# A change to a kernel

A Trainium2 kernel in raw Bass. Each change is traced through the code before it is run; then its result is given, and at the end why.

## The inputs

From the reference program:

~~~python
D_MODEL = 1024
BATCH = 1
SEQ = 256
DEPTH = 2
MIX_WIDTH = D_MODEL
N_MIX_GROUPS = 4
GROUP_WIDTH = MIX_WIDTH // N_MIX_GROUPS
HEAD_DIM = 64
N_HEADS_G = GROUP_WIDTH // HEAD_DIM
NORM_EPS = 1e-6
NEG_INF = -1e30
ROPE_THETA = 500000.0
ROPE_DIMS = HEAD_DIM // 4
RET_THETA = 10000.0
RET_CHUNK = 128
MOBA_BLOCK = 256
MOBA_TOPK = 3
SSM_D_INNER = GROUP_WIDTH
SSM_HEADDIM = 64
SSM_HEADS = SSM_D_INNER // SSM_HEADDIM
SSM_NGROUPS = 2
SSM_D_STATE = 128
SSM_CONV = 4
SSM_CHUNK = 256
SSM_CONV_CH = SSM_D_INNER + 2 * SSM_NGROUPS * SSM_D_STATE
NSA_CMP_BLOCK = 32
NSA_CMP_STRIDE = 16
NSA_CMP_HIDDEN = 256
NSA_SLC_BLOCK = 64
NSA_SLC_TOPK = 16
NSA_WINDOW = 512
NSA_FORCE_BONUS = 1e6
PEER_HEADS = 8
PEER_NKEYS = 128
PEER_EXPERTS = PEER_NKEYS * PEER_NKEYS
PEER_KEY_DIM = 128
PEER_TOPK = 16
PEER_TOKEN_BLOCK = 128
Q_BLOCK = 128
SEQ_MULTIPLE = 256
IN_COLS = sum(w for _, w in IN_SPLITS)
kernel_name = 'hybrid_ret_moba_ssd_nsa_peer'
_drawn_inputs = setup_inputs
def setup_inputs(seed: int = 0) -> dict:
    key = jax.random.key(seed)
    k = jax.random.split(key, 23)
    f32 = jnp.float32
    L = DEPTH
    def normal(kk, shape, scale):
        return scale * jax.random.normal(kk, shape, f32)
    def gain(kk, shape):
        return 1.0 + 0.05 * jax.random.normal(kk, shape, f32)
    flat_cmp = NSA_CMP_BLOCK * HEAD_DIM
    dt0 = jnp.exp(jax.random.uniform(k[7], (L, SSM_HEADS), f32, math.log(1e-3), math.log(1e-1)))
    return {
        'x': normal(k[0], (BATCH, SEQ, D_MODEL), 1.0),
        'norm_mix': gain(k[1], (L, D_MODEL)),
        'w_in': normal(k[2], (L, D_MODEL, IN_COLS), D_MODEL ** -0.5),
        'ret_norm': gain(k[3], (L, GROUP_WIDTH)),
        'ssm_conv_w': normal(k[4], (L, SSM_CONV, SSM_CONV_CH), SSM_CONV ** -0.5),
        'ssm_conv_b': normal(k[5], (L, SSM_CONV_CH), 0.02),
        'ssm_dt_bias': dt0 + jnp.log(-jnp.expm1(-dt0)),
        'ssm_a_log': jnp.log(jax.random.uniform(k[8], (L, SSM_HEADS), f32, 1.0, 16.0)),
        'ssm_d': gain(k[9], (L, SSM_HEADS)),
        'ssm_norm': gain(k[10], (L, SSM_D_INNER)),
        'nsa_pe_k': normal(k[11], (L, NSA_CMP_BLOCK, HEAD_DIM), 0.1),
        'nsa_w1_k': normal(k[12], (L, flat_cmp, NSA_CMP_HIDDEN), flat_cmp ** -0.5),
        'nsa_w2_k': normal(k[13], (L, NSA_CMP_HIDDEN, HEAD_DIM), NSA_CMP_HIDDEN ** -0.5),
        'nsa_pe_v': normal(k[14], (L, NSA_CMP_BLOCK, HEAD_DIM), 0.1),
        'nsa_w1_v': normal(k[15], (L, flat_cmp, NSA_CMP_HIDDEN), flat_cmp ** -0.5),
        'nsa_w2_v': normal(k[16], (L, NSA_CMP_HIDDEN, HEAD_DIM), NSA_CMP_HIDDEN ** -0.5),
        'w_out': normal(k[17], (L, MIX_WIDTH, D_MODEL), MIX_WIDTH ** -0.5),
        'norm_ffn': gain(k[18], (L, D_MODEL)),
        'peer_wq': normal(k[19], (L, D_MODEL, PEER_HEADS * 2 * PEER_KEY_DIM), D_MODEL ** -0.5),
        'peer_keys': normal(k[20], (L, PEER_HEADS, 2, PEER_NKEYS, PEER_KEY_DIM), PEER_KEY_DIM ** -0.5),
        'peer_u': normal(k[21], (L, PEER_EXPERTS, D_MODEL), D_MODEL ** -0.5),
        'peer_v': normal(k[22], (L, PEER_EXPERTS, D_MODEL), PEER_HEADS ** -0.5),
        'norm_final': gain(k[6], (D_MODEL,)),
    }
def setup_inputs(seed=0):
    import zlib
    import numpy as np
    out = dict(_drawn_inputs(seed))
    spreads = {}
    factors = {'nsa_pe_k': 4.192}
    for name, (base, spread) in spreads.items():
        noise = np.random.default_rng([zlib.crc32(name.encode()), seed]).standard_normal(out[name].shape)
        drawn = base * np.exp(spread * noise) if base else spread * noise
        out[name] = jnp.asarray(drawn.astype(out[name].dtype))
    for name, factor in factors.items():
        out[name] = (out[name] * factor).astype(out[name].dtype)
    return out
~~~

## The kernel

This version passes the check below. Parts that the changes do not touch are left out, as marked.

~~~python
from contextlib import ExitStack
import numpy as np
import concourse.bass as bass
from concourse import mybir
F32 = mybir.dt.float32
F32R = mybir.dt.float32r
F16 = mybir.dt.float16
U32 = mybir.dt.uint32
ALU = mybir.AluOpType
ACT = mybir.ActivationFunctionType
AX = mybir.AxisListType
P = 128
DEPTH, SEQ, D = 2, 256, 1024
TT = SEQ // P
DC = D // P
# ... lines 16 to 19 left out
CONV = 4
CMP_LEN, CMP_STRIDE = 32, 16
NCMP = (SEQ - CMP_LEN) // CMP_STRIDE + 1
# ... lines 23 to 29 left out
N_XBC, N_PROJ, N_OUT, N_WQ = 3, 18, 4, 8
OUT0 = N_PROJ
WQ0 = OUT0 + N_OUT
PROJ = [0, 1, 2, 3, 4, 5, 6, 11, 12, 13, 14, 15, 16, 17]
SPLIT = PROJ + [OUT0 + k for k in range(N_OUT)] + [WQ0 + k for k in range(N_WQ)]
KEY0 = 2 * (WQ0 + N_WQ)
N_KEYS = 2
U0 = KEY0 + N_KEYS
HK = KEYS // 2
# ... lines 39 to 57 left out
QT_BANK = (0, 1, 4, 5)
# ... lines 59 to 63 left out
CONSTS = {}
# ... lines 65 to 71 left out
PARAMS = {}
# ... lines 73 to 79 left out
def shape_constants():
    c = np.zeros((P, NCONST), np.float32)
    def put(name, a):
        lo, hi = CONSTS[name]
# ... lines 84 to 99 left out
        both = [np.concatenate([co, co], 1), np.concatenate([-si, si], 1)]
# ... lines 101 to 125 left out
class Signals:
    def __init__(self, sem):
        self.s_par = sem("s_par")
        self.landed = [sem(f"landed{i}") for i in range(SLOTS)]
        self.piece_done = sem("piece_done")
        self.mix_hi = sem("mix_hi")
        self.mix_used = sem("mix_used")
        self.mix_lo = sem("mix_lo")
# ... lines 134 to 138 left out
        self.hh_ready = sem("hh_ready")
        self.hl_ready = sem("hl_ready")
        self.sq_ready = sem("sq_ready")
        self.diag_ready = sem("diag_ready")
# ... lines 143 to 145 left out
        self.h_done = sem("h_done")
# ... lines 147 to 168 left out
        self.x_added = sem("x_added")
        self.qt_evac = sem("qt_evac")
        self.key_done = sem("key_done")
        self.key_evac = sem("key_evac")
# ... lines 173 to 176 left out
        self.o_ready = sem("o_ready")
        self.w_done = sem("w_done")
        self.w_used = sem("w_used")
# ... lines 180 to 185 stand in the diff
        def sb(name, shape, dt=F32):
            return ctx.enter_context(nc.sbuf_tensor(name, shape, dt))
# ... lines 188 to 196 left out
        id_in = ctx.enter_context(nc.semaphore("id_in"))
        p_sq = ctx.enter_context(nc.semaphore("p_sq"))
# ... lines 199 to 223 left out
        X = sb("X", [P, TT, D])
        WF = sb("WF", [P, D])
        ring = sb("ring", [P, SLOTS, PIECE])
        HX = sb("HX", [P, 2, DC, SEQ], F32R)
        HH, HL = HX[:, 0, :, :], HX[:, 1, :, :]
        WH = sb("WH", [P, 2, PIECE], F32R)
        WL = sb("WL", [P, 2, PIECE], F32R)
        G = sb("G", [P, KEYS, SEQ])
        CN = sb("CN", [P, NCONST])
        PR = sb("PR", [P, NPARAM])
        ones = sb("ones", [P, P])
        DG = sb("DG", [P, TT, P])
        NS = sb("NS", [P, 16])
        ssum = NS[:, 0:4].rearrange("p (t h) -> p t h", t=TT)
        mean, root, rs, nt = (NS[:, i:i + TT] for i in (4, 6, 8, 10))
# ... lines 239 to 244 left out
        PS = ctx.enter_context(nc.psum_tensor("PS", [P, 8, 512], F32))
        def cn(name, lo=0, hi=None):
            a, b = CONSTS[name]
            return CN[:, a + lo:(b if hi is None else a + hi)]
        def pr(name, lo=0, hi=None):
            a, b = PARAMS[name]
            return PR[:, a + lo:(b if hi is None else a + hi)]
        ident = cn("ident")
        Gf = G[:, :, :].rearrange("p e t -> p (e t)")
        used = [0]
        def region(width):
            lo = used[0]
# ... lines 257 to 260 left out
        XC = region(6 * SEQ).rearrange("p (b n) -> p b n", b=6)
# ... lines 262 to 275 left out
        BL = region(2 * CHUNKS * 32).rearrange("p (s j c) -> p s j c", s=2, j=CHUNKS)
# ... lines 277 to 284 left out
        def small(n):
            lo = _s[0]
            _s[0] += n
            assert _s[0] <= 256
            return SM[:, lo:lo + n]
# ... lines 290 to 299 left out
        rrs_ps, grs_ps = PS[:, 7, 0:8], PS[:, 7, 8:12]
        rvar, rrs, gnt, rroot, groot = (small(8) for _ in range(5))
# ... lines 302 to 307 stand in the diff
        EQ = late(0, 2048).rearrange("p (h k a) -> p h k a", h=HEADS, k=TOPK)
        EQ2 = late(2048, 2048).rearrange("p (h k a) -> p h k a", h=HEADS, k=TOPK)
# ... lines 310 to 328 left out
        GH, GL = HL[:, 0:SLOTS, :], HL[:, SLOTS:2 * SLOTS, :]
        bank = [PS[:, b, :] for b in range(8)]
        def h_part(k, c):
            return bank[H_BANK[k][c // 2]][:, c % 2 * SEQ:(c % 2 + 1) * SEQ]
        with nc.Block() as block:
            @block.sync
            def _(sp):
                for k in range(4):
                    t, h = k // 2, k % 2 * 512
                    sp.dma_start(X[:, t, h:h + 512], x_t[:, t, h:h + 512]).then_inc(x_in[k], 16)
                sp.dma_start(cn("ident"), consts[:, 0:P]).then_inc(id_in, 16)
                for layer in range(DEPTH):
# ... lines 341 to 347 stand in the diff
                            sp.wait_ge(last.vlo_ready, TILES - SLOTS + (s - V0) % SLOTS + 1)
                        sp.dma_start(ring[:, s, :], stream[layer, s]).then_inc(L.landed[s], 16)
                    if layer == 0:
                        sp.dma_start(CN[:, P:NCONST], consts[:, P:NCONST]).then_inc(cn_in, 16)
                        sp.dma_start(WF[:, :], w_last).then_inc(wf_in, 16)
                    with sp.Fori(1, U0 // SLOTS + 1) as r:
                        for s in range(SLOTS):
                            sp.wait_ge(L.piece_done, r * SLOTS + (s - SLOTS + 1))
                            sp.dma_start(ring[:, s, :], stream[layer, r * SLOTS + s]).then_inc(L.landed[s], 16)
                    for n in range(SLOTS * (U0 // SLOTS + 1), U0 + SLOTS):
                        sp.wait_ge(L.piece_done, n - SLOTS + 1)
                        sp.dma_start(ring[:, n % SLOTS, :], stream[layer, n]).then_inc(L.landed[n % SLOTS], 16)
                    with sp.Fori(0, TILES // SLOTS) as r:
                        for s in range(SLOTS):
                            sp.wait_ge(L.lo_ready, r * SLOTS + (s + 1))
                            n = U0 + SLOTS + s
                            sp.dma_start(ring[:, n % SLOTS, :], stream[layer, r * SLOTS + n]).then_inc(L.landed[n % SLOTS], 16)
                    with sp.Fori(0, TILES // SLOTS - 1) as r:
                        for s in range(SLOTS):
                            sp.wait_ge(L.vlo_ready, r * SLOTS + (s + 1))
                            n = V0 + SLOTS + s
                            sp.dma_start(ring[:, n % SLOTS, :], stream[layer, r * SLOTS + n]).then_inc(L.landed[n % SLOTS], 16)
                for t in range(TT):
                    sp.wait_ge(f_out, t + 1)
                    sp.dma_start(out_t[:, t, :], X[:, t, :]).then_inc(stored, 16)
                sp.wait_ge(wf_in, 16)
                sp.wait_ge(stored, 16 * TT)
            @block.gpsimd
            def _(pool):
                for layer in range(DEPTH):
                    L = signals[layer]
                    last = signals[layer - 1]
                    nc.gpsimd.memset(BL[:, :, :, NCMP:32], 0.0).then_inc(padded, 1)
                    nc.gpsimd.memset(HV[:, :, :, :, :], 0.0).then_inc(padded, 1)
                    def low(b, slot, done):
                        nc.gpsimd.tensor_tensor(WL[:, b, :], ring[:, slot, :], WH[:, b, :].bitcast(F32),
                                                ALU.subtract).then_inc(done, 1)
                    pieces = [slot_of(u, k) for u in SPLIT for k in range(2)]
                    for q, n in enumerate(pieces):
                        pool.wait_ge(L.mix_hi, q + 1)
                        if q >= 2:
                            pool.wait_ge(L.piece_done, pieces[q - 2] + 1)
                        elif layer > 0:
# ... lines 391 to 399 stand in the diff
                        low(k % 2, (U0 + k) % SLOTS, L.lo_ready)
                    with pool.Fori(1, TILES // SLOTS) as r:
                        for s in range(SLOTS):
                            pool.wait_ge(L.hi_ready, r * SLOTS + (s + 1))
                            pool.wait_ge(L.piece_done, r * SLOTS + (U0 + s - 1))
                            low(s % 2, (U0 + s) % SLOTS, L.lo_ready)
                    def low_g(s, tile, value):
                        pool.wait_ge(L.gh_ready, value)
                        nc.gpsimd.tensor_tensor(GL[:, s, :], G[:, tile, :], GH[:, s, :].bitcast(F32),
                                                ALU.subtract).then_inc(L.gl_ready, 1)
# ... lines 410 to 417 left out
            def _(pe):
                for layer in range(DEPTH):
                    L = signals[layer]
                    last = signals[layer - 1]
                    def piece(n):
                        pe.wait_ge(L.landed[n % SLOTS], 16 * (n // SLOTS + 1))
                        return ring[:, n % SLOTS, :]
# ... lines 425 to 436 stand in the diff
                    def parts(s):
                        return [W[:, s % 2, :].rearrange("p (c m) -> p c m", c=DC) for W in (WH, WL)]
                    def by_column(u, b, first=0):
                        for k in range(2):
                            q = 2 * SPLIT.index(u) + k
                            o = bank[b][:, k * SEQ:(k + 1) * SEQ]
                            wh, wl = parts(q)
                            pe.wait_ge(L.mix_hi, q + 1)
                            for i, c in enumerate(range(DC)):
                                if first and k == 0:
                                    pe.wait_ge(L.hl_ready, first - 1 + i + 1)
                                nc.tensor.matmul(o, wh[:, c, :], HH[:, c, :], start=(i == 0), stop=False)
                                mm = nc.tensor.matmul(o, wh[:, c, :], HL[:, c, :], start=False, stop=False)
                            mm.then_inc(L.mix_used, 1)
                            pe.wait_ge(L.mix_lo, q + 1)
                            for c in range(DC):
                                mm = nc.tensor.matmul(o, wl[:, c, :], HH[:, c, :], start=False, stop=(c == DC - 1))
                            mm.then_inc(L.piece_done, 1)
                    def by_token(u, b, k):
                        q = 2 * SPLIT.index(u) + k
                        wh, wl = [W[:, q % 2, :].rearrange("p (c m) -> p c m", c=DC // 2) for W in (WH, WL)]
                        def product(h, w, c, t):
                            return nc.tensor.matmul(bank[b][:, t * 256:(t + 1) * 256],
# ... lines 460 to 462 left out
                                                    skip_group_check=True)
                        pe.wait_ge(L.mix_hi, q + 1)
# ... lines 465 to 468 left out
                        mm.then_inc(L.mix_used, 1)
                        pe.wait_ge(L.mix_lo, q + 1)
# ... lines 471 to 473 left out
                        mm.then_inc(L.piece_done, 1)
# ... lines 475 to 524 left out
                        for h in range(NH):
                            pe.wait_ge(L.exp_done, 8 * g + 2 * h + 2)
                            turn([buf[:, h, i * P:(i + 1) * P] for i in range(3)])
# ... lines 528 to 534 stand in the diff
                        k = sets[0]
                        if k >= 2:
                            pe.wait_ge(L.tr_evac, k - 1)
                        for i, (c, t) in enumerate([(c, t) for c in cs for t in range(TT)]):
                            for e in range(2):
                                mm = nc.tensor.matmul(bank[2 + k % 2][HD * e:HD * e + HD, i * P:(i + 1) * P],
                                                      Y[:, t, c:c + HD], ident, start=True, stop=True,
# ... lines 542 to 554 left out
                    def compress(m):
# ... lines 556 to 564 left out
                        mm.then_inc(L.piece_done, 1)
# ... lines 566 to 669 left out
                    def m_turn(k, ready, n):
                        c = M_PAIRS[k][0]
                        pe.wait_ge(ready, n)
                        if k >= 2:
                            pe.wait_ge(L.hl_ready, DC + k - 1)
# ... lines 675 to 680 left out
                    def out_piece(k, h):
                        q = 2 * SPLIT.index(OUT0 + k) + h
                        wh, wl = [W[:, q % 2, :].rearrange("p (c n) -> p c n", c=2) for W in (WH, WL)]
                        c0 = M_PAIRS[k][0]
                        end = k == N_OUT - 1
                        def product(m, w, c, t):
                            return nc.tensor.matmul(bank[OUT_BANK[2 * t + h]], m[:, c0 + c, t * P:(t + 1) * P], w[:, c, :],
                                                    start=(k == 0 and c == 0 and m is HH and w is wh),
                                                    stop=(end and c == 1 and w is wl))
                        def uppers(t):
                            for c in range(2):
                                product(HH, wh, c, t)
                                mm = product(HL, wh, c, t)
                            return mm
                        def lowers(t):
                            product(HH, wl, 0, t)
                            return product(HH, wl, 1, t)
                        pe.wait_ge(L.mix_hi, q + 1)
                        if end and h == 1:
# ... lines 700 to 705 stand in the diff
                            uppers(0)
                            uppers(1).then_inc(L.mix_used, 1)
                            pe.wait_ge(L.mix_lo, q + 1)
                            lowers(0)
                            lowers(1).then_inc(L.piece_done, 1)
# ... lines 711 to 719 left out
                    pe.wait_ge(L.hl_ready, DC + 1)
# ... lines 721 to 724 left out
                    pe.wait_ge(L.hl_ready, DC + 2)
                    out_piece(1, 0)
                    m_turn(3, L.m_ready, 3)
                    out_piece(1, 1)
                    for k in (2, 3):
# ... lines 730 to 757 stand in the diff
                        for t in range(TT):
                            for quad in range(2):
                                if sets_k >= 4:
                                    pe.wait_ge(L.key_evac, sets_k - 3)
                                for i in range(4):
                                    b = quad * 4 + i
                                    mm = nc.tensor.matmul(bank[sets_k % 4][:, i * P:(i + 1) * P],
                                                          QT[:, 8 * kp + b, t * P:(t + 1) * P], w[:, b, :],
                                                          start=True, stop=True)
                                mm.then_inc(L.piece_done if t == TT - 1 and quad == 1 else L.key_done, 1)
                                sets_k += 1
                    def experts_in(s, ready):
                        o = bank[4 + s // 2][:, s % 2 * SEQ:(s % 2 + 1) * SEQ]
                        wh, wl = parts(s)
# ... lines 772 to 779 left out
                        mm.then_inc(L.piece_done, 1)
# ... lines 781 to 787 left out
                    def wide_in(s, ready):
                        wide(bank[WIDE_BANK[s]], *parts(s), (L.hi_ready, ready), (L.lo_ready, ready), L.hi_used)
                    def rounds_wide(lo, hi):
                        with pe.Fori(lo, hi) as r:
# ... lines 792 to 797 stand in the diff
                    pe.wait_ge(L.key_evac, 8)
                    pe.wait_ge(L.rt_ready, 3 * TT)
                    for k in range(3):
                        for t in range(TT):
                            o = bank[k][:, t * P:(t + 1) * P] if k < 2 else w_whole[:, t, :]
                            mm = nc.tensor.transpose(o, RT[:, t, k, :], ident)
# ... lines 804 to 823 left out
                    def experts_out(s, ready, first=False, last=False):
                        wh, wl = WH[:, s % 2, :], WL[:, s % 2, :]
# ... lines 826 to 874 left out
            def _(act):
# ... lines 876 to 882 left out
                for layer in range(DEPTH):
                    L = signals[layer]
                    last = signals[layer - 1]
# ... lines 886 to 890 left out
                    def upper(q):
                        n = slot_of(SPLIT[q // 2], q % 2)
                        act.wait_ge(*arrival(n))
                        if q >= 2:
                            act.wait_ge(L.mix_used, q - 1)
                            act.wait_ge(L.mix_lo, q - 1)
                        elif layer > 0:
                            act.wait_ge(last.hi_used, 2 * TILES - 1 + q)
                            act.wait_ge(last.vlo_ready, TILES - 1 + q)
                        nc.scalar.copy(WH[:, q % 2, :], ring[:, n % SLOTS, :]).then_inc(L.mix_hi, 1)
# ... lines 901 to 942 left out
                    def upper_h(k, weight, c):
                        act.wait_ge(L.h_done, DC // 2 * k + c // 2 + 1)
                        nc.scalar.mul(HH[:, c, :], h_part(k, c), pr(weight, c, c + 1)).then_inc(L.hh_ready, 1)
# ... lines 946 to 1021 left out
                    def taken_m(k):
# ... lines 1023 to 1025 left out
                        if norm_weight is None:
                            nc.scalar.copy(HH[:, c:c + 2, :], src).then_inc(L.hh_ready, 1)
                        else:
                            nc.scalar.mul(HH[:, c, :], src[:, 0, :], pr(norm_weight, 0, 1))
                            nc.scalar.mul(HH[:, c + 1, :], src[:, 1, :], pr(norm_weight, 1, 2)).then_inc(L.hh_ready, 1)
                    first_out = 2 * len(PROJ)
                    first_wq = first_out + 2 * N_OUT
                    taken_m(0)
                    upper(first_out + 1)
                    rough_root(rvar, rroot, L.g_var, g_rs, 1)
                    rough_root(gvar, groot[:, 0:4], L.g_var, g_rs, 2)
                    upper(first_out + 2)
                    taken_m(1)
                    upper(first_out + 3)
                    taken_m(2)
                    upper(first_out + 4)
# ... lines 1042 to 1057 stand in the diff
                        act.wait_ge(*arrival(U0 + k))
                        if k >= 2:
                            act.wait_ge(L.hi_used, k - 1)
                            act.wait_ge(L.lo_ready, k - 1)
                        else:
                            act.wait_ge(L.mix_used, 2 * len(SPLIT) - 1 + k)
                            act.wait_ge(L.mix_lo, 2 * len(SPLIT) - 1 + k)
# ... lines 1065 to 1071 left out
                    def high_v(r, s):
                        q, n = arrival(V0 + s)
                        act.wait_ge(q, r * 16 + n)
                        act.wait_ge(L.hi_used, r * SLOTS + (TILES + s - 1))
                        act.wait_ge(L.vlo_ready, r * SLOTS + (s - 1))
# ... lines 1077 to 1090 stand in the diff
                        nc.scalar.activation(acts, acts, ACT.Gelu).then_inc(L.gelu_done, 1)
                    def rounds_gelu(lo, hi):
                        with act.Fori(lo, hi) as r:
# ... lines 1094 to 1111 left out
                    def gelu_pair(q):
                        act.wait_ge(L.piece_done, U0 + HK + 2 * q + 2)
                        src = bank[4 + q % 2].rearrange("p (e n) -> p e n", e=2)
                        lo = HK + 2 * q
# ... lines 1116 to 1121 left out
                    def keep(g):
# ... lines 1123 to 1125 left out
                        nc.scalar.mul(G[:, n:TILES, 4 * g:4 * g + 4], w[:, n:TILES, :], 1 / W_SCALE).then_inc(L.w_used, 1)
# ... lines 1127 to 1178 left out
            def _(dve):
                nc.vector.memset(ones[:, :], 1.0).then_inc(s_ones, 1)
                n = [0]
                for layer in range(DEPTH):
                    L = signals[layer]
                    last = signals[layer - 1]
                    def step(ins):
                        n[0] += 1
                        ins.then_inc(dve_step, 1)
# ... lines 1188 to 1195 left out
                        step(V.tensor_tensor(t, r, r, ALU.mult))
                        step(V.scalar_tensor_tensor(out=t, in0=t, scalar=-0.5, in1=v, op0=ALU.mult, op1=ALU.mult))
                        return V.scalar_tensor_tensor(out=r, in0=t, scalar=1.5, in1=r, op0=ALU.add, op1=ALU.mult)
# ... lines 1199 to 1228 stand in the diff
                        src = bank[3 - k % 2].rearrange("p (c n) -> p c n", c=2)
                        if norm_weight is None:
                            V.tensor_tensor(HL[:, c:c + 2, :], src, HH[:, c:c + 2, :].bitcast(F32),
                                            ALU.subtract).then_inc(L.hl_ready, 1)
                        else:
                            for i in range(2):
                                ins = V.scalar_tensor_tensor(out=HL[:, c + i, :], in0=src[:, i, :],
                                                             scalar=pr(norm_weight, i, i + 1),
                                                             in1=HH[:, c + i, :].bitcast(F32), op0=ALU.mult,
                                                             op1=ALU.subtract)
                            ins.then_inc(L.hl_ready, 1)
# ... lines 1240 to 1255 left out
                    def masked(buf, first, hs):
                        for h in hs:
                            dve.wait_ge(L.sc_done, first + h + 1)
                            V.tensor_tensor(buf[:, h, :], bank[4 + h % 2][:, 0:384], cn("negq"), ALU.add).then_inc(L.sc_evac, 1)
                    def maxima(g, buf, first):
                        dve.wait_ge(L.sc_evac, first + NH)
# ... lines 1262 to 1270 left out
                    def nsa_factor(g, kind):
                        dve.wait_ge(L.exp_done, 8 * g + 8)
                        step(V.reciprocal(rinv[g], rsum[g]))
                        if kind is not None:
                            step(V.tensor_tensor(rinv[g].rearrange("p (t h) -> p t h", t=TT),
# ... lines 1276 to 1282 stand in the diff
                        step(nc.vector.tensor_copy(iota1, cn("iota", 0, P)))
                    conv = pr("conv_w", 0, 30)
                    step(V.tensor_scalar(conv, conv, 0.5, None, ALU.mult))
                    w = pr("conv_w").rearrange("p (b j) -> p b j", b=6)
                    for u in range(N_XBC):
                        dve.wait_ge(L.piece_done, 2 * u + 2)
                        src = bank[u % 2].rearrange("p (k n) -> p k n", k=2)
                        for k in range(2):
                            b = 2 * u + k
                            ins = V.tensor_scalar(XC[:, b, :], src[:, k, :], w[:, b, CONV - 1:CONV],
                                                  pr("conv_b", b, b + 1), ALU.mult, ALU.add)
                        step(ins)
                        for late in range(1, CONV):
                            for k in range(2):
                                b = 2 * u + k
                                ins = V.scalar_tensor_tensor(out=XC[:, b, late:SEQ], in0=src[:, k, 0:SEQ - late],
# ... lines 1299 to 1302 left out
                            else:
                                ins.then_inc(L.conv_ready, 1)
# ... lines 1305 to 1312 left out
                    for s, pe_name in enumerate(("pe_k", "pe_v")):
                        k2 = K2[:, s, :].rearrange("p (c j e) -> p e j c", e=2, j=CMP_STRIDE // 2)
                        for hi in range(2):
                            src = k2[:, 0, :, hi:hi + NCMP]
                            ins = V.tensor_tensor(BL[:, s, 8 * hi:8 * hi + 8, 0:NCMP], src,
# ... lines 1318 to 1320 left out
                    for u in range(N_XBC):
                        dve.wait_ge(conv_tanh, N_XBC * layer + u + 1)
                        ins = V.scalar_tensor_tensor(out=XC[:, 2 * u:2 * u + 2, :],
# ... lines 1324 to 1471 left out
                    dve.wait_ge(L.piece_done, 2 * WQ0 - 1)
                    add_x(0, 0, OUT_BANK[0])
# ... lines 1474 to 1487 stand in the diff
                    folds, spent = [0], [-FOLD_LEAD]
                    def spend(columns):
# ... lines 1490 to 1494 left out
                    def top16(rows, vals, idxs):
                        n = rows[0].shape[-1]
                        for r, v in zip(rows, vals):
                            ins = V.max(v[:, 0:8], r)
                        step(ins)
                        spend(len(rows) * (n + FIXED_COLUMNS))
                        for r, v, i in zip(rows, vals, idxs):
                            V.max_index(i[:, 0:8], v[:, 0:8], r)
                            ins = V.match_replace(r, v[:, 0:8], r, -3e38)
                            spend(2 * n + 3 * FIXED_COLUMNS)
                        step(ins)
                        for r, v in zip(rows, vals):
                            ins = V.max(v[:, 8:16], r)
                        step(ins)
                        spend(len(rows) * (n + FIXED_COLUMNS))
                        for r, v, i in zip(rows, vals, idxs):
                            ins = V.max_index(i[:, 8:16], v[:, 8:16], r)
                            spend(n + FIXED_COLUMNS)
                        step(ins)
                    for kp in range(N_KEYS):
                        for t in range(TT):
                            dve.wait_ge(L.key_evac, 4 * kp + 2 * t + 2)
# ... lines 1517 to 1568 left out
                    def one_hot(g):
                        for i in range(4):
# ... lines 1571 to 1573 left out
                            parts = PS[:, 2 + t // P, 0:2 * P].rearrange("p (a n) -> p a n", a=2)[:, :, t % P]
                            ins = V.scalar_tensor_tensor(out=O1[slot].rearrange("p (a n) -> p a n", a=2),
# ... lines 1576 to 1587 left out
                    def weigh_pair(q):
                        cut, lo = 4 * first_direct(q), HK + 2 * q
# ... lines 1590 to 1647 left out
    L, k, n = w.shape
    return w.reshape(L, DC, P, n // P, P).transpose(0, 3, 2, 1, 4).reshape(L, n // P, P, PIECE)
def by_token(w):
    L = w.shape[0]
    return w.reshape(L, 2, DC // 2, P, 256).transpose(0, 1, 3, 2, 4).reshape(L, 2, P, PIECE)
def lay_out(inp):
    f = {k: np.asarray(v) for k, v in inp.items()}
    L = DEPTH
# ... lines 1656 to 1686 left out
    def put(name, a):
        lo, hi = PARAMS[name]
# ... lines 1689 to 1704 left out
    last = np.broadcast_to(f["norm_final"].reshape(1, D), (P, D))
# ... lines 1706 to 1719 left out
~~~

## The check

Each version is built for the chip and then run in the instruction-level simulator with its race detector on. The run must end, and the outputs must be finite and agree with the reference within bounds. A version can fail by a data race, a semaphore race, a deadlock, NaN or inf, wrong values, a read of memory that it has not written, or a refusal by the build. The simulator fills memory that was never written with NaN and refuses most reads of bytes that still belong to an earlier tile.

## Change 1, to the kernel above

~~~diff
--- before.py
+++ after.py
@@ -180,6 +180,7 @@
         self.w_mul = sem("w_mul")
         self.pair_done = sem("pair_done")
         self.vlo_ready = sem("vlo_ready")
+        self.ht_scaled = sem("ht_scaled")
 def program(nc, x_t, stream, params, consts, w_last, out_t):
     ctx = ExitStack()
     with ctx:
@@ -302,6 +303,7 @@
         rbase = 64 * SEQ
         def late(lo, width):
             return Gf[:, rbase + lo:rbase + lo + width]
+        HX2 = Gf[:, 48 * SEQ:64 * SEQ].bitcast(F32R).rearrange("p (a c n) -> p a c n", a=2, c=DC)
         QT = late(0, 4096).rearrange("p (b n) -> p b n", b=16)
         S = late(4096, 4096).rearrange("p (t b n) -> p t b n", t=TT, b=16)
         CAND = [late(8192 + 2048 * t, 2048).rearrange("p (h n) -> p h n", h=HEADS) for t in range(TT)]
@@ -341,7 +343,7 @@
                     L = signals[layer]
                     last = signals[layer - 1]
                     if layer > 0:
-                        sp.wait_ge(last.hl_ready, 2 * DC + N_OUT)
+                        sp.wait_ge(last.hl_ready, 3 * DC + N_OUT)
                     sp.dma_start(PR[:, :], params[layer]).then_inc(L.s_par, 16)
                     for s in range(SLOTS):
                         if layer > 0:
@@ -391,9 +393,10 @@
                             pool.wait_ge(last.piece_done, PIECES - 1 + q)
                         if q == 0:
                             pool.wait_ge(L.diag_ready, TT)
-                        if n == 2 * WQ0:
-                            pool.wait_ge(L.diag_ready, 2 * TT)
                         low(q % 2, n % SLOTS, L.mix_lo)
+                    pool.wait_ge(L.piece_done, KEY0)
+                    pool.wait_ge(L.hl_ready, 3 * DC + N_OUT)
+                    nc.gpsimd.tensor_copy(HX[:, 1, :, :], HX2[:, 1, :, :].bitcast(F32)).then_inc(L.hl_ready, 1)
                     for k in range(SLOTS):
                         pool.wait_ge(L.hi_ready, k + 1)
                         pool.wait_ge(L.piece_done, U0 + k - 1 if k >= 2 else KEY0 + k - 1)
@@ -425,12 +428,14 @@
                     def spin(o, n):
                         for _ in range(n):
                             nc.tensor.matmul(o, ones[:, :], ones[:, :], start=True, stop=True)
-                    def h_turn(k):
-                        spin(h_part(k, 0)[:, 0:P], 9 if k else 11)
-                        pe.wait_ge(L.diag_ready, TT * (k + 1))
+                    def raw_turn(c, t):
+                        return nc.tensor.transpose(h_part(1, c)[:, t * P:(t + 1) * P], X[:, t, c * P:(c + 1) * P], ident)
+                    def h_turn():
+                        spin(h_part(0, 0)[:, 0:P], 11)
+                        pe.wait_ge(L.diag_ready, TT)
                         for c in range(DC):
                             for t in range(TT):
-                                o = h_part(k, c)[:, t * P:(t + 1) * P]
+                                o = h_part(0, c)[:, t * P:(t + 1) * P]
                                 mm = nc.tensor.matmul(o, X[:, t, c * P:(c + 1) * P], DG[:, t, :], start=True, stop=True)
                             if c % 2 == 1:
                                 mm.then_inc(L.h_done, 1)
@@ -528,7 +533,7 @@
                     if layer == 0:
                         pe.wait_ge(s_ones, 1)
                         spin(h_part(0, 0)[:, 0:P], 13)
-                    h_turn(0)
+                    h_turn()
                     for n in (0, 1, 2, 3, 4, 5):
                         project(n)
                     def turn_twice(cs):
@@ -700,6 +705,12 @@
                             uppers(0)
                             pe.wait_ge(L.mix_lo, q + 1)
                             lowers(0).then_inc(L.half_done, 1)
+                            pe.wait_ge(L.x_added, 2)
+                            for c in range(DC // 2):
+                                raw_turn(c, 0)
+                                mm = raw_turn(c, 1)
+                                if c % 2 == 1:
+                                    mm.then_inc(L.h_done, 1)
                             uppers(1).then_inc(L.mix_used, 1)
                             lowers(1).then_inc(L.piece_done, 1)
                         else:
@@ -730,28 +741,58 @@
                         pe.wait_ge(L.hl_ready, DC + k + 1)
                         out_piece(k, 0)
                         out_piece(k, 1)
-                    h_turn(1)
+                    pe.wait_ge(L.x_added, 3)
+                    for c in range(DC // 2, DC):
+                        raw_turn(c, 0)
+                    q0 = 2 * SPLIT.index(WQ0)
+                    def first_two(k, c):
+                        pe.wait_ge(L.hl_ready, DC + N_OUT + c + 1)
+                        return nc.tensor.matmul(bank[QT_BANK[k]], parts(q0 + k)[0][:, c, :], HX[:, :, c, :],
+                                                start=(c == 0), stop=False, skip_group_check=True)
+                    pe.wait_ge(L.mix_hi, q0 + 1)
+                    for c in range(3):
+                        first_two(0, c)
                     pe.wait_ge(L.x_added, 4)
-                    def wide(o, wh, wl, hi, lo, used, first=0):
+                    for c in range(DC // 2, DC):
+                        mm = raw_turn(c, 1)
+                        if c % 2 == 1:
+                            mm.then_inc(L.h_done, 1)
+                    pe.wait_ge(L.mix_hi, q0 + 2)
+                    for c in range(3):
+                        first_two(1, c)
+                    for c in range(3, DC):
+                        used = [first_two(k, c) for k in range(2)]
+                    for mm in used:
+                        mm.then_inc(L.mix_used, 1)
+                    def wide_low(o, wl, lo):
+                        pe.wait_ge(*lo)
+                        for c in range(DC):
+                            mm = nc.tensor.matmul(o[:, 0:SEQ], wl[:, c, :], HH[:, c, :], start=False,
+                                                  stop=(c == DC - 1), skip_group_check=True)
+                        mm.then_inc(L.piece_done, 1)
+                    def wide(o, wh, wl, hi, lo, used):
                         pe.wait_ge(*hi)
                         for c in range(DC):
-                            if first:
-                                pe.wait_ge(L.hl_ready, first + c)
                             mm = nc.tensor.matmul(o, wh[:, c, :], HX[:, :, c, :], start=(c == 0), stop=False,
                                                   skip_group_check=True)
                         mm.then_inc(used, 1)
-                        pe.wait_ge(*lo)
-                        for c in range(DC):
-                            mm = nc.tensor.matmul(o[:, 0:SEQ], wl[:, c, :], HH[:, c, :], start=False, stop=(c == DC - 1),
-                                                  skip_group_check=True)
-                        mm.then_inc(L.piece_done, 1)
-                    for k in range(2 * N_WQ):
+                        wide_low(o, wl, lo)
+                    for k in range(2):
+                        wide_low(bank[QT_BANK[k]], parts(q0 + k)[1], (L.mix_lo, q0 + k + 1))
+                    for k in range(2, 2 * N_WQ):
                         if k >= 4:
                             pe.wait_ge(L.qt_evac, k - 3)
-                        q = 2 * SPLIT.index(WQ0) + k
-                        wide(bank[QT_BANK[k % 4]], *parts(q), (L.mix_hi, q + 1), (L.mix_lo, q + 1), L.mix_used,
-                             first=(DC + N_OUT + 1 if k == 0 else 0))
+                        if k == 6:
+                            pe.wait_ge(L.qt_evac, 5)
+                            pe.wait_ge(L.diag_ready, 2 * TT)
+                            nc.tensor.matmul(bank[QT_BANK[0]][:, 0:SEQ], ones[:, :], DG[:, :, :].rearrange("p t n -> p (t n)"),
+                                             start=True, stop=True).then_inc(L.h_done, 1)
+                        if k == 8:
+                            pe.wait_ge(L.ht_scaled, 1)
+                        wide(bank[QT_BANK[k % 4]], *parts(q0 + k), (L.mix_hi, q0 + k + 1), (L.mix_lo, q0 + k + 1),
+                             L.mix_used)
                     pe.wait_ge(L.qt_evac, 2 * N_WQ)
+                    pe.wait_ge(L.hl_ready, 3 * DC + N_OUT)
                     sets_k = 0
                     for kp in range(N_KEYS):
                         w = piece(KEY0 + kp).rearrange("p (b n) -> p b n", b=8)
@@ -792,6 +833,8 @@
                             for s in range(SLOTS):
                                 pe.wait_ge(L.folded, r * SLOTS + (s - 3))
                                 wide_in(s, r * SLOTS + (s + 1))
+                    pe.wait_ge(L.hh_ready, 3 * DC + N_OUT + 1)
+                    pe.wait_ge(L.hl_ready, 3 * DC + N_OUT + 1)
                     for s in range(SLOTS):
                         wide_in(s, s + 1)
                     rounds_wide(1, TURN_ROUND)
@@ -1042,16 +1085,27 @@
                     taken_m(3)
                     for q in range(5, 2 * N_OUT + 1):
                         upper(first_out + q)
+                    for c in range(DC // 2):
+                        upper_h(1, "norm_ffn", c)
+                    upper(first_wq + 1)
+                    for c in range(DC // 2, DC):
+                        upper_h(1, "norm_ffn", c)
                     squares(0, 0, 1)
                     squares(1, 0, 2)
+                    upper(first_wq + 2)
                     squares(0, 1, 3)
                     squares(1, 1, 4)
+                    upper(first_wq + 3)
+                    upper(first_wq + 4)
                     rough_root(mean, root, L.var_ready, L.rs_ready, 2)
-                    upper(first_wq + 1)
-                    for c in range(DC):
-                        upper_h(1, "norm_ffn", c)
-                    for q in range(2, 2 * N_WQ):
+                    def upper_pair(j):
+                        act.wait_ge(L.ht_scaled, j + 2)
+                        for c in (2 * j, 2 * j + 1):
+                            nc.scalar.copy(HX2[:, 0, c, :], h_part(1, c)).then_inc(L.hh_ready, 1)
+                    for q in range(5, 2 * N_WQ):
                         upper(first_wq + q)
+                        if 9 <= q < 9 + DC // 2:
+                            upper_pair(q - 9)
                     def high(b, slot):
                         nc.scalar.copy(WH[:, b, :], ring[:, slot, :]).then_inc(L.hi_ready, 1)
                     def high_k(k):
@@ -1077,14 +1131,16 @@
                         high(s % 2, (U0 + s) % SLOTS)
                     for k in range(2):
                         high_k(k)
+                    act.wait_ge(L.diag_ready, 2 * TT)
                     for k in range(8):
                         kp, t, quad = k // 4, k // 2 % 2, k % 2
                         if k % 4 == 3:
                             act.wait_ge(L.piece_done, KEY0 + kp + 1)
                         else:
                             act.wait_ge(L.key_done, 3 * kp + k % 4 + 1)
-                        nc.scalar.copy(S[:, t, 8 * kp + 4 * quad:8 * kp + 4 * quad + 4, :],
-                                       bank[k % 4].rearrange("p (b n) -> p b n", b=4)).then_inc(L.key_evac, 1)
+                        nc.scalar.mul(S[:, t, 8 * kp + 4 * quad:8 * kp + 4 * quad + 4, :],
+                                      bank[k % 4].rearrange("p (b n) -> p b n", b=4),
+                                      rs[:, t:t + 1]).then_inc(L.key_evac, 1)
                     for k in (2, 3):
                         high_k(k)
                     def gelu_wide(acts):
@@ -1199,30 +1255,33 @@
                     def add_x(t, h, b):
                         V.tensor_tensor(X[:, t, h * 512:h * 512 + 512], X[:, t, h * 512:h * 512 + 512], bank[b],
                                         ALU.add).then_inc(L.x_added, 1)
-                    def norm(k, weight):
-                        if k == 1:
-                            dve.wait_ge(L.sq_ready, 4)
-                        elif layer > 0:
-                            dve.wait_ge(last.sq_ready, 8)
-                        else:
-                            dve.wait_ge(p_sq, 4)
-                            dve.wait_ge(id_in, 16)
+                    def variance(k):
                         V.scalar_tensor_tensor(out=mean, in0=ssum[:, :, 0], scalar=EPS, in1=ssum[:, :, 1], op0=ALU.add,
                                                op1=ALU.add).then_inc(L.var_ready, 1)
                         dve.wait_ge(L.var_ready, k + 1)
+                    def root_and_diagonal(k):
                         dve.wait_ge(L.rs_ready, k + 1)
                         step(V.reciprocal(rs, root))
                         step(newton(mean, rs, nt))
                         for t in range(TT):
                             V.tensor_scalar(DG[:, t, :], ident, rs[:, t:t + 1], None, ALU.mult).then_inc(L.diag_ready, 1)
-                        if k == 0:
-                            dve.wait_ge(L.s_par, 16)
+                    def lower_h(k, weight, c):
+                        if c % 2 == 0:
+                            dve.wait_ge(L.hh_ready, (DC + N_OUT) * k + c + 2)
+                        V.scalar_tensor_tensor(out=HL[:, c, :], in0=h_part(k, c), scalar=pr(weight, c, c + 1),
+                                               in1=HH[:, c, :].bitcast(F32), op0=ALU.mult,
+                                               op1=ALU.subtract).then_inc(L.hl_ready, 1)
+                    def norm_mix():
+                        if layer > 0:
+                            dve.wait_ge(last.sq_ready, 8)
+                        else:
+                            dve.wait_ge(p_sq, 4)
+                            dve.wait_ge(id_in, 16)
+                        variance(0)
+                        root_and_diagonal(0)
+                        dve.wait_ge(L.s_par, 16)
                         for c in range(DC):
-                            if c % 2 == 0:
-                                dve.wait_ge(L.hh_ready, (DC + N_OUT) * k + c + 2)
-                            V.scalar_tensor_tensor(out=HL[:, c, :], in0=h_part(k, c), scalar=pr(weight, c, c + 1),
-                                                   in1=HH[:, c, :].bitcast(F32), op0=ALU.mult,
-                                                   op1=ALU.subtract).then_inc(L.hl_ready, 1)
+                            lower_h(0, "norm_mix", c)
                     def lower_m(k):
                         c, norm_weight = M_PAIRS[k]
                         dve.wait_ge(L.hh_ready, DC + k + 1)
@@ -1276,7 +1335,7 @@
                                                  rinv[g].rearrange("p (t h) -> p t h", t=TT),
                                                  gate.rearrange("p (t k h) -> p t k h", t=TT, k=3)[:, :, kind, :],
                                                  ALU.mult))
-                    norm(0, "norm_mix")
+                    norm_mix()
                     if layer == 0:
                         dve.wait_ge(cn_in, 16)
                         nc.vector.tensor_copy(iota3[:, :, 0:IC], cn("iota").rearrange("p (a b) -> p a b", a=3))
@@ -1474,14 +1533,48 @@
                     add_x(1, 0, OUT_BANK[2])
                     dve.wait_ge(L.half_done, 1)
                     add_x(0, 1, OUT_BANK[1])
+                    for c in range(3):
+                        lower_h(1, "norm_ffn", c)
                     dve.wait_ge(L.piece_done, 2 * WQ0)
                     add_x(1, 1, OUT_BANK[3])
-                    norm(1, "norm_ffn")
+                    for c in range(3, DC):
+                        lower_h(1, "norm_ffn", c)
                     def halves(dst, b):
                         return V.tensor_reduce(dst, bank[b].rearrange("p (a n) -> p n a", a=2), AX.X, ALU.add)
-                    for k in range(2 * N_WQ):
+                    def query(k):
                         dve.wait_ge(L.piece_done, 2 * WQ0 + k + 1)
                         halves(QT[:, k, :], QT_BANK[k % 4]).then_inc(L.qt_evac, 1)
+                    def scale_pair(j):
+                        for c in (2 * j, 2 * j + 1):
+                            ins = V.scalar_tensor_tensor(out=h_part(1, c), in0=h_part(1, c),
+                                                         scalar=pr("norm_ffn", c, c + 1),
+                                                         in1=DG[:, :, :].rearrange("p t n -> p (t n)"), op0=ALU.mult,
+                                                         op1=ALU.mult)
+                        ins.then_inc(L.ht_scaled, 1)
+                    def lower_pair(j):
+                        dve.wait_ge(L.hh_ready, 2 * DC + N_OUT + 2 * j + 2)
+                        for c in (2 * j, 2 * j + 1):
+                            V.tensor_tensor(HX2[:, 1, c, :], h_part(1, c), HX2[:, 0, c, :].bitcast(F32),
+                                            ALU.subtract).then_inc(L.hl_ready, 1)
+                    for k in range(3):
+                        query(k)
+                    dve.wait_ge(L.sq_ready, 4)
+                    variance(1)
+                    query(3)
+                    root_and_diagonal(1)
+                    query(4)
+                    query(5)
+                    dve.wait_ge(L.h_done, DC + 1)
+                    V.tensor_copy(DG[:, :, :].rearrange("p t n -> p (t n)"),
+                                  bank[QT_BANK[0]][:, 0:SEQ]).then_inc(L.ht_scaled, 1)
+                    dve.wait_ge(L.ht_scaled, 1)
+                    for k in range(6, 2 * N_WQ):
+                        query(k)
+                        if k < 6 + DC // 2:
+                            scale_pair(k - 6)
+                        if 9 <= k < 9 + DC // 2:
+                            lower_pair(k - 9)
+                    V.tensor_copy(HX[:, 0, :, :], HX2[:, 0, :, :].bitcast(F32)).then_inc(L.hh_ready, 1)
                     def fold(k):
                         dve.wait_ge(L.piece_done, U0 + k + 1)
                         halves(G[:, k, :], WIDE_BANK[k % 4]).then_inc(L.folded, 1)
~~~

### Trace

1. Hunks in order.
- New semaphore `ht_scaled`.
- New view `HX2`: `Gf[:, 48*SEQ:64*SEQ]` bitcast to F32R, shape [P,2,DC,SEQ].
- SP: the `PR` reload waits for `hl_ready` at 3·DC+N_OUT = 28 instead of 20.
- Pool: the `diag_ready` 2·TT wait is dropped; a copy HX2[:,1] to HL is added.
- PE: `raw_turn` (transposes of X into `h_part(1,c)`), `h_turn` for k=0 only.
- PE `out_piece` end: turns of c=0..3 after `x_added` 2.
- PE WQ phase: remaining turns, `first_two`, `wide_low`, a ones×DG matmul into bank `QT_BANK[0]`, new waits.
- PE: waits `hh_ready` 29 and `hl_ready` 29 before `wide_in`.
- ACT: reordered, `upper_pair` writes HX2[:,0].
- ACT: key evacuation becomes a multiply by `rs[:, t]`.
- DVE: `norm` split; `scale_pair`, `lower_pair`, DG overwrite, copy HX2[:,0] to HH.

2. Counts. DC=8, N_OUT=4, TT=2, OUT0=18, WQ0=22, KEY0=60. `hl_ready`: norm_mix 1..8, `lower_m` 9..12, `lower_h(1)` 13..20, `lower_pair` 21..28, Pool copy 29. `hh_ready`: 1..8, `taken_m` 9..12, `upper_h(1)` 13..20, `upper_pair` 21..28, DVE copy 29. `h_done`: 1..4, turns 5,6 (c=1,3), 7,8 (c=5,7), DG matmul 9. The waits 28, 29 and `DC + 1` = 9 match. `upper_h(1,c)` waits 4+c//2+1 = 5..8, matching.

3. Can two producers meet one `hl_ready` wait? Pool increments only after `pool.wait_ge(L.hl_ready, 28)`, so 29 follows DVE's 28. For `hh_ready`, DVE's copy follows `lower_pair(3)`, which waited for 20+6+2 = 28; the DVE queue is strict FIFO. `ht_scaled` has DVE as its only producer: 1 from the DG copy, 2..5 from `scale_pair`.

4. Early turns. After `x_added` 2 the PE reads X[:, 0/1, 0:512] (c<4), written by `add_x(0,0)` and `add_x(1,0)`, the first two increments. After 3 it reads X[:,0,512:], from `add_x(0,1)`; after 4, X[:,1,512:]. Each read is covered. `H_BANK` and `OUT_BANK` are left out, so bank disjointness cannot be checked against printed lines.

5. ACT overwrites HH early: `upper_h(1,c)` for c=0..3 writes HH[:, c] after `h_done` 5 or 6. The PE still issues `uppers(1)` and `lowers(1)` after those turns. Do they read the same chunks? They read `m[:, c0 + c, ...]` with `c0 = M_PAIRS[3][0]`, and `M_PAIRS` is left out. If c0 is 4 or 6 no overlap exists. Earlier pieces finished before the turns, as the Trainium skill ("TensorE: Matmul & The Clock Gate") states matmuls start and end in program order. Chunks 4..7 wait for `h_done` 7, 8, issued after `lowers(1)`.

6. Deadlock at the out/WQ seam? DVE: `add_x(0,1)`, then `lower_h(1,0)` waits `hh_ready` 14, `lower_h(1,2)` waits 16. ACT first runs `upper(first_out+q)` to q=8. With first_out=28, `upper(36)` waits `mix_used` 35 and `mix_lo` 35: pieces up to index 34, which is `out_piece(3,0)`. Met. Then `upper_h` c=0..3 needs `h_done` 5, 6, which need `x_added` 2. `upper(37)` needs `mix_used` 36, from `uppers(1)`, unblocked. PE: `first_two(0,c)` for c<3 needs `hl_ready` 13..15, given before `add_x(1,1)`; that add needs `piece_done` 44 from `lowers(1)`. Then `x_added` 4, `h_done` 7, 8, `mix_hi` 38, `hl_ready` 16..20 follow. No cycle.

7. Pool low for q=36 waits `mix_hi` 37 and the completion of piece 34; q=37 waits piece 35. `upper(38)` waits `mix_lo` 37 and, from `used[0]`, `mix_used` 37. `used[0]` is the c=7 matmul of k=0, the last reader of WH slot 0. Correct.

8. Middle of the WQ phase. DVE runs `query(0..2)`, then waits `sq_ready` 4. ACT order: squares, `upper(38)`, squares, `upper(39)`, `upper(40)`, `rough_root`. `upper(40)` needs `mix_used` 39 (k=2) and Pool's low 38: met. `rough_root` needs `var_ready` 2, after `query(2)`. `query(3)` needs piece 39, whose upper came before. `root_and_diagonal(1)` gets `rs_ready` 2. PE k=4 waits `qt_evac` 1, k=5 waits 2 and `mix_hi` 42 from `upper(41)`, after the root. At k=6 the PE waits `qt_evac` 5 (`query(4)` has read bank 0) and `diag_ready` 4. DVE runs `query(5)`, waits `h_done` 9, copies. At k=8 the PE reuses bank 0 after `ht_scaled` 1. Live and ordered.

9. DG overwrite: the matmul reading DG increments `h_done` to 9, which DVE waits for; `dve.wait_ge(L.ht_scaled, 1)` fences the same-engine read by `scale_pair`. The next layer's DG write follows on DVE after many steps.

10. `scale_pair(j)` rewrites `h_part(1,c)` in PSUM, fp32, one PSUM input. Prior ACT reads are covered by `lower_h`'s wait on `hh_ready` (c=6 waits 20). Prior DVE reads incremented `hl_ready` to 20, which the PE awaited, and `query` waits on later PE work. `upper_pair(j)` waits `ht_scaled` j+2; `lower_pair(j)` waits 22+2j. One pair is one bank, so ACT and DVE alternate on it. Timing: `scale_pair` at k=6..9; `upper_pair(0)` after `upper(45)`, which needs piece k=7; `lower_pair(0)` after `query(9)`, which needs only `upper(45)`. `upper_pair(3)` after q=12 needs `ht_scaled` 5, given at k=9. No cycle. The key matmuls reuse banks 0..3 after the new `hl_ready` 28.

11. Copies into HX. Pool writes HL after `piece_done` 60, when all 16 WQ pieces finished reading, and after `hl_ready` 28. DVE writes HH after `query(15)`, which waited `piece_done` 60, and after ACT's HX2 writes (28). The PE reads after 29/29.

12. HX2 aliases G tiles 48..63, just below `rbase`. Later writes of those tiles come through `fold` on DVE first, after `piece_done` U0+k+1, whose matmuls follow the wait on 29, so Pool's read is done. Earlier mixer `region` use of those tiles ended before the out projection on the PE chain; its extent is left out. The previous layer's readers of G precede this layer's residual.

13. Legality. `nc.scalar.copy` into F32R and `V.tensor_tensor` into F32R have fp32 element size in SBUF. The DVE and Pool `tensor_copy` write an F32R destination from an F32 view in SBUF, which Pool can reach. The Trainium skill does not say whether a location written both as F32 and F32R, or such a copy, is refused; the matmuls read only HX, whose writers all emit F32R. This stays an open build risk.

14. Values. Queries now use unnormalised h×weight; scores are linear in h, so multiplying S by `rs[:, t]` (partition = token) restores them. ACT waits `diag_ready` 4 before reading `rs`. ones^T × diag(rs) broadcasts rs along partitions at column t·128+n, the layout of `h_part`. Expert input is x·w·rs, split into high and low. Low = PSUM value minus rounded high; recopying rounded values leaves them unchanged. `PR` reload waits 28, after `scale_pair`'s last `norm_ffn` read.

15. Weighing. No printed line shows a race, a miscount or a cycle. The remaining risks are unseen: `M_PAIRS[3]` overlapping chunks 0..3, bank overlap, a refusal over F32R. The riskiest new access is the Pool copy into HL, closed by `pool.wait_ge(L.piece_done, KEY0)` and the PE's wait for `hl_ready` 29. The forecast is a pass.

Verdict before the run: it passes the check (chance of passing: 66 in 100).

### Result

The version passed the check. It also gave the right result on a Trainium2 chip.

## Why change 1 passed

A near version failed with a data race:

~~~text
PsumBankConflict: PSUM bank conflict (core 0): DVE READ(PS) and the earlier Activation READ(PS) both use PSUM bank 4, partitions 0-31, and nothing orders them: the earlier instruction is Activation instruction #10 and engine DVE is only synchronized with Activation instructions through #9.
Prior Instruction I-5886 : ACT Activation wait:S[h_done_0]>=1 out=[dt.float32r@HX_set+256:[[4096, 128], [1, 256]]] in=[dt.float32@PS_set+2304:[[4096, 128], [1, 256]], 0, dt.float32@PR_set+1:[[478, 128], [1, 1]], 0] func=ActivationFunctionType.Identity  update:S[hh_ready_0]++1
[cut]
~~~

From that version to this one (the hunks that bear on the fault; one other is left out):

~~~diff
--- before.py
+++ after.py
@@ -1099,12 +1099,12 @@
                     upper(first_wq + 4)
                     rough_root(mean, root, L.var_ready, L.rs_ready, 2)
-                    def upper_n(c):
-                        act.wait_ge(L.ht_scaled, c + 2)
-                        nc.scalar.copy(HX2[:, 0, c, :], h_part(1, c)).then_inc(L.hh_ready, 1)
+                    def upper_pair(j):
+                        act.wait_ge(L.ht_scaled, j + 2)
+                        for c in (2 * j, 2 * j + 1):
+                            nc.scalar.copy(HX2[:, 0, c, :], h_part(1, c)).then_inc(L.hh_ready, 1)
                     for q in range(5, 2 * N_WQ):
                         upper(first_wq + q)
-                        if q >= 9:
-                            upper_n(q - 9)
-                    upper_n(DC - 1)
+                        if 9 <= q < 9 + DC // 2:
+                            upper_pair(q - 9)
                     def high(b, slot):
                         nc.scalar.copy(WH[:, b, :], ring[:, slot, :]).then_inc(L.hi_ready, 1)
@@ -1267,5 +1267,6 @@
                             V.tensor_scalar(DG[:, t, :], ident, rs[:, t:t + 1], None, ALU.mult).then_inc(L.diag_ready, 1)
                     def lower_h(k, weight, c):
-                        dve.wait_ge(L.hh_ready, (DC + N_OUT) * k + c + 1)
+                        if c % 2 == 0:
+                            dve.wait_ge(L.hh_ready, (DC + N_OUT) * k + c + 2)
                         V.scalar_tensor_tensor(out=HL[:, c, :], in0=h_part(k, c), scalar=pr(weight, c, c + 1),
                                                in1=HH[:, c, :].bitcast(F32), op0=ALU.mult,
@@ -1544,12 +1545,16 @@
                         dve.wait_ge(L.piece_done, 2 * WQ0 + k + 1)
                         halves(QT[:, k, :], QT_BANK[k % 4]).then_inc(L.qt_evac, 1)
-                    def scale_h(c):
-                        V.scalar_tensor_tensor(out=h_part(1, c), in0=h_part(1, c), scalar=pr("norm_ffn", c, c + 1),
-                                               in1=DG[:, :, :].rearrange("p t n -> p (t n)"), op0=ALU.mult,
-                                               op1=ALU.mult).then_inc(L.ht_scaled, 1)
-                    def lower_n(c):
-                        dve.wait_ge(L.hh_ready, 2 * DC + N_OUT + c + 1)
-                        V.tensor_tensor(HX2[:, 1, c, :], h_part(1, c), HX2[:, 0, c, :].bitcast(F32),
-                                        ALU.subtract).then_inc(L.hl_ready, 1)
+                    def scale_pair(j):
+                        for c in (2 * j, 2 * j + 1):
+                            ins = V.scalar_tensor_tensor(out=h_part(1, c), in0=h_part(1, c),
+                                                         scalar=pr("norm_ffn", c, c + 1),
+                                                         in1=DG[:, :, :].rearrange("p t n -> p (t n)"), op0=ALU.mult,
+                                                         op1=ALU.mult)
+                        ins.then_inc(L.ht_scaled, 1)
+                    def lower_pair(j):
+                        dve.wait_ge(L.hh_ready, 2 * DC + N_OUT + 2 * j + 2)
+                        for c in (2 * j, 2 * j + 1):
+                            V.tensor_tensor(HX2[:, 1, c, :], h_part(1, c), HX2[:, 0, c, :].bitcast(F32),
+                                            ALU.subtract).then_inc(L.hl_ready, 1)
                     for k in range(3):
                         query(k)
~~~

The likeliest break is the banks behind `h_part(k, c)`. Chunks 2j and 2j+1 share one bank (`H_BANK[k][c // 2]`), and ScalarE and VectorE both touch it. The Trainium skill ("PSUM — Partial Sum Buffer") states that two engines on one bank and quadrant at once collide, reads against reads and disjoint columns included.

The near version waited per chunk: `lower_h` took `hh_ready` at `c + 1`, so DVE read chunk 0 after ACT's first multiply only. The message agrees with the skill page. The ACT read waits `h_done_0>=1`, writes `HX_set+256` and scales by `PR_set+1`, which is `upper_h` for k=0, c=1 in bank 4. DVE is synchronized through #9, not #10; its read is likely `lower_h` for c=0.

The passing version keeps the base kernel's guard, `if c % 2 == 0: dve.wait_ge(L.hh_ready, (DC + N_OUT) * k + c + 2)`: value 2 for c=0, both ACT reads done. The new steps follow the same pairing. `scale_pair(j)` increments `ht_scaled` once, after both writes; `upper_pair(j)` waits j+2; `lower_pair(j)` waits 2·8+4+2j+2 = 22+2j, after both copies. The per-chunk `upper_n` and `lower_n` likely share the hazard, but no message reaches them (not run).

The trace in hindsight. Step 10 decided it: "One pair is one bank, so ACT and DVE alternate on it", with waits j+2 and 22+2j. It read the `lower_h` wait mainly as cover for `scale_pair`, not as the bank guard the near version lacked.

Step 12 is unproved, not shown false, in "Later writes of those tiles come through `fold`" as the only path: `keep(g)` also writes `G[:, n:TILES, ...]`, but `n` is left out, so whether that reaches tiles 48..63 cannot be read.

Steps 4, 5 and 12 rested on left-out lines (`H_BANK`, `OUT_BANK`, `M_PAIRS`, `region` extent); step 6's "`out_piece(3,0)`" for piece 34 does not, since `q = 2 * SPLIT.index(OUT0 + k) + h` is printed and gives 34 without `M_PAIRS`. The pass settles those overlaps for the race detector and the F32R build doubt of step 13; the chip run gave the right result.

To carry over. When a change splits or moves ScalarE and VectorE accesses to PSUM views that share a bank, check that each wait covers the other engine's last access to the whole bank, not only to the same columns; count semaphore values per bank, reads against reads included.
